# A change to a kernel

A Trainium2 kernel in raw Bass. Each change is traced through the code before it is run; then its result is given, and at the end why.

## The inputs

From the reference program:

~~~python
D_MODEL = 1024
BATCH = 1
SEQ = 1024
DEPTH = 1
DEC_BATCH = 8
DEC_SEQ = 1
PAST_LEN = 8192
PAGE_SIZE = 128
D_MIX = D_MODEL
ATTN_WIDTH = D_MIX // 2
S5_WIDTH = D_MIX - ATTN_WIDTH
HEAD_DIM = 64
V_DIM = 2 * HEAD_DIM
N_HEADS = ATTN_WIDTH // V_DIM
ROT_DIM = HEAD_DIM // 4
ROPE_THETA = 500000.0
Q_BLOCK = 128
S5_GROUP = 16
S5_GROUPS = S5_WIDTH // S5_GROUP
S5_STATE = 64
N_GROUPS_MOE = 4
EXP_PER_GROUP = 8
N_EXPERTS = N_GROUPS_MOE * EXP_PER_GROUP
TOP_K_IN_GROUP = 2
D_EXPERT = D_MODEL // 4
PROJ_COLS = 2 * N_HEADS * HEAD_DIM * 2 + N_HEADS * V_DIM + S5_WIDTH
EPS = 1e-5
NEG_INF = -1e30
kernel_name = "hymba_diffattn_s5_hmoe_step"
~~~

The reference program's inputs, by name, type and shape:

~~~text
x_prompt: float32 [1, 1024, 1024]
x_sample: float32 [8, 1, 1024]
cache_k: float32 [1, 640, 128, 8, 64]
cache_v: float32 [1, 640, 128, 4, 128]
state_s5_re: float32 [1, 8, 32, 64]
state_s5_im: float32 [1, 8, 32, 64]
page_table: int32 [8, 64]
ln1_g: float32 [1, 1024]
w_in: float32 [1, 1024, 2048]
lambda_q1: float32 [1, 64]
lambda_k1: float32 [1, 64]
lambda_q2: float32 [1, 64]
lambda_k2: float32 [1, 64]
subln_g: float32 [1, 128]
s5_a_re: float32 [1, 32, 64]
s5_a_im: float32 [1, 32, 64]
s5_log_dt: float32 [1, 32]
s5_b_re: float32 [1, 32, 64, 16]
s5_b_im: float32 [1, 32, 64, 16]
s5_c_re: float32 [1, 32, 16, 64]
s5_c_im: float32 [1, 32, 16, 64]
s5_d: float32 [1, 512]
w_glu: float32 [1, 512, 512]
b_glu: float32 [1, 512]
w_out: float32 [1, 1024, 1024]
ln2_g: float32 [1, 1024]
w_router_group: float32 [1, 1024, 4]
b_router_group: float32 [1, 4]
w_router_expert: float32 [1, 4, 1024, 8]
b_router_expert: float32 [1, 4, 8]
w_gate: float32 [1, 32, 1024, 256]
w_up: float32 [1, 32, 1024, 256]
w_down: float32 [1, 32, 256, 1024]
ln_f_g: float32 [1024]
~~~

## The kernel

This version passes the check below. Parts that the changes do not touch are left out, as marked.

~~~python
import numpy as np
import concourse.bass as bass
from concourse import mybir
from contextlib import ExitStack
SEQ, NB, D = 1024, 8, 1024
TT = SEQ + NB
KD = D // 128
NT = SEQ // 128
H, HD, VD = 4, 64, 128
QKW = 2 * H * HD
PROJ = 4 * QKW
NPAGE, PG = 64, 128
# ... lines 13 to 16 left out
NROT = 8
G5, W5, P5 = 32, 16, 64
NP5 = G5 // 2
CH = 8
NC = SEQ // CH
NE, EG, NG = 32, 8, 4
DE = D // 4
# ... lines 24 to 30 stand in the diff
GELU_C = float(np.sqrt(2.0 / np.pi))
C_ID, C_ONE, C_UP, C_MASK = 0, 128, 256, 384
C_SUM = 512
C_NEG = 640
# ... lines 35 to 38 left out
def make_plan():
# ... lines 40 to 44 left out
    pro = [(9.85, ("u", s)) for s in range(NT)]
    pend = None
    for i in range(NT):
# ... lines 48 to 51 left out
        pro += [(1.5, ("qt", i))]
        for h in range(H):
            pro += [(2 + .6 * (i + 1), ("s", i, h))]
            if pend is not None:
# ... lines 56 to 64 stand in the diff
        pro += [(8.2, ("out", i, 0)), (8.2, ("out", i, 1))] + ([(4, ("ht", i - 1))] if i else [])
    total, wsum = sum(c for c, _ in pro), sum(w for w, _ in dec)
    plan, t, n, due = [("stats",), ("dqkv",), ("dprep",)], 0.0, 0, 0.0
    for c, x in pro:
# ... lines 69 to 92 left out
def hymba_step(nc, io):
    f32, i32, u32 = mybir.dt.float32, mybir.dt.int32, mybir.dt.uint32
    ALU, ACT, AX = mybir.AluOpType, mybir.ActivationFunctionType, mybir.AxisListType.X
    MUL, ADD, SUB, MAX, MIN = ALU.mult, ALU.add, ALU.subtract, ALU.max, ALU.min
    PLAN = make_plan()
    USE = {}
    for unit in PLAN:
# ... lines 100 to 102 left out
    for unit in PLAN:
        if unit[0] in ("stats", "dout", "ht") or (unit[0] == "av" and unit[2] == H - 1):
            POW[unit] = len(POW)
    ctx = ExitStack()
    with ctx:
        def sb(name, shape, dt=f32):
            return ctx.enter_context(nc.sbuf_tensor(name, shape, dt))
        def sem(name):
            return ctx.enter_context(nc.semaphore(name))
        consts = sb("consts", [128, C_END])
        ident, ones = consts[:, C_ID:C_ID + 128], consts[:, C_ONE:C_ONE + 128]
# ... lines 114 to 119 left out
        xm = sb("xm", [128, KD, TT])
        ring = sb("ring", [128, RING, 512])
        dvu = sb("dvu", [NB, 2 * QKW])
# ... lines 123 to 136 left out
        rtf = rt[:, :, :, :].rearrange("p a b c -> p (a b c)")
        def region(base, size, pat=None, /, **kw):
            v = arena[:, base:base + size]
            return v if pat is None else v.rearrange(pat, **kw)
# ... lines 141 to 153 left out
        PT5 = region(4608, 4096, "p (m j q) -> p m j q", m=2, j=NP5)
        PB = region(8704, 4096, "p (m j s h) -> p m j s h", m=2, j=NP5, s=CH)
        U = region(8704, 4608, "p (g c) -> p g c", g=G5)
        Hs = region(13312, 4640, "p (m j c) -> p m j c", m=2, j=NP5)
        Ksb = region(17952, 4096, "p (g q) -> p g q", g=G5)
        Z = region(17952, 4096, "p (g s h) -> p g s h", g=G5, s=CH)[0:2 * NB]
        Bt = region(13312, 4096, "p (m j s h) -> p m j s h", m=2, j=NP5, s=CH)
        yT = region(17952, 4 * TT, "p (k n) -> p k n", k=4)
        usb = region(22080, 4096, "p (s n) -> p s n", s=CH)
        par = region(26176, 48, "p (a j) -> p a j", a=3)
        bc = region(26224, 1024, "p (a m j h) -> p a m j h", a=2, m=2, j=NP5)
# ... lines 165 to 176 stand in the diff
        h2 = region(17408, 2048, "p (s n) -> p s n", s=2)
        h2T = region(19456, 2048, "p (s k n) -> p s k n", s=2, k=KD)
        wr = sb("wr", [128, KD, 36])
# ... lines 180 to 186 stand in the diff
        wts = sb("wts", [128, 2, NT + 1])
        plan_t = sb("plan_t", [1, MAXT + 2], i32)
        R = [region(b, 9 * 128, "p (t n) -> p t n", t=9) for b in (21504, 22656)]
        TO = [region(b, 9 * MAXT, "p (t n) -> p t n", t=9) for b in (23808, 24240)]
# ... lines 191 to 207 left out
        ps_full = [sem(f"ps_full{i}") for i in range(3)]
        ps_free = [sem(f"ps_free{i}") for i in range(3)]
        s_cst, s_lamv, s_lam = sem("s_cst"), sem("s_lamv"), sem("s_lam")
        s_wk = [sem(f"s_wk{k}") for k in range(KD)]
        s_xk = [sem(f"s_xk{k}") for k in range(KD)]
        s_pg = [sem(f"s_pg{k}") for k in range(RING // GRP)]
        s_pgfree = sem("s_pgfree")
        s_tab = sem("s_tab")
        s_sq, s_sqread, s_xg, s_rstd = sem("s_sq"), sem("s_sqread"), sem("s_xg"), sem("s_rstd")
        s_dq, s_drope, s_dst, s_qbd = sem("s_dq"), sem("s_drope"), sem("s_dst"), sem("s_qbd")
        s_u = sem("s_u")
        s_qk, s_v, s_rope, s_kst, s_qkT = sem("s_qk"), sem("s_v"), sem("s_rope"), sem("s_kst"), sem("s_qkT")
        s_vst = sem("s_vst")
        s_mx, s_exp, s_comb, s_ATs, s_att = sem("s_mx"), sem("s_exp"), sem("s_comb"), sem("s_ATs"), sem("s_att")
        s_ms, s_rs = sem("s_ms"), sem("s_rs")
        s_mix = sem("s_mix")
        s_score, s_evac, s_nk, s_m1, s_mT, s_mrep, s_mb, s_nb, s_pexp = (sem(x) for x in (
            "s_score", "s_evac", "s_nk", "s_m1", "s_mT", "s_mrep", "s_mb", "s_nb", "s_pexp"))
# ... lines 226 to 241 stand in the diff
        m_st = [sem(f"m_st{n}") for n in range(2)]
        m_T, m_hT, m_gu, m_th, m_he, m_heT, m_heS, m_y, m_ys = (sem(x) for x in (
            "m_T", "m_hT", "m_gu", "m_th", "m_he", "m_heT", "m_heS", "m_y", "m_ys"))
        s_stored = sem("s_stored")
        s_row, s_col = sem("s_row"), sem("s_col")
        s_zero, s_zst = sem("s_zero"), sem("s_zst")
        f_g = [sem(f"f_g{n}") for n in range(NT + 1)]
        f_gf, f_x, f_sq, f_ms, f_rs, f_out, f_st, f_sc = (sem(x) for x in (
            "f_gf", "f_x", "f_sq", "f_ms", "f_rs", "f_out", "f_st", "f_sc"))
        def slot(*key):
            return W[USE[key] % 3]
        def filled(*key):
            return ps_full[USE[key] % 3], USE[key] // 3 + 1
# ... lines 255 to 263 left out
        def _(sp):
            sp.dma_start(ptab[:, :], io["page_table"]).then_inc(s_tab, 16)
            for k in range(KD):
                sp.dma_start(xm[:, k, :], io["xT"][k, :, :]).then_inc(s_xk[k], 16)
# ... lines 268 to 296 left out
            for i in range(NT + 1):
                sp.wait_ge(f_out, i + 1)
                if i < NT:
                    sp.dma_start(io["y_p"][i, :, :], x1[:, i, :]).then_inc(f_st, 16)
                else:
                    sp.dma_start(io["y_s"], x1[0:NB, NT, :]).then_inc(f_st, 16)
            sp.wait_ge(f_st, 16 * (NT + 1))
        @block.gpsimd
        def _(gp):
# ... lines 306 to 312 stand in the diff
            gp.dma_start(lamv[:, :, :], io["lamv"].partition_broadcast(128)).then_inc(s_lamv, 16)
            def stats():
                gp.memset(qpad[:, :, :, :], 0.0).then_inc(s_qbd, 1)
                gp.wait_ge(s_cst, 112)
# ... lines 317 to 322 left out
            def root(x, key):
                gp.wait_ge(s_ms, POW[key] + 1)
                gp.tensor_tensor(x, x, consts[:, C_NH:C_NH + 1].to_broadcast(list(x.shape)), ALU.pow).then_inc(s_rs, 1)
# ... lines 326 to 330 left out
            def dqkv():
                gp.wait_ge(s_drope, 1)
                gp.dma_start(io["v_s"], dvu[:, 0:QKW]).then_inc(s_dst, 16)
                gp.wait_ge(s_drope, 1)
                gp.dma_start(io["k_s"], qk[0:NB, QKW:2 * QKW]).then_inc(s_dst, 16)
            def u(s):
                gp.wait_ge(s_u, s + 1)
                gp.dma_start(io["u_scratch"][:, s, :], qk[:, QKW * (s % 2):QKW * (s % 2) + QKW]).then_inc(s_ust[s % 2], 16)
            def qt(i):
                gp.wait_ge(s_rope, i + 1)
                gp.dma_start(io["k_p"][i, :, :], qk[:, QKW:2 * QKW]).then_inc(s_kst, 16)
                gp.wait_ge(s_v, i + 1)
                gp.dma_start(io["v_p"][i, :, :], V[:, i, :]).then_inc(s_vst, 16)
            def s5a():
                gp.wait_ge(*filled("oT", NT - 1))
                gp.wait_ge(s_kst, 16 * NT)
                gp.wait_ge(s_vst, 16 * NT)
                for n in range(2):
# ... lines 349 to 358 stand in the diff
                gp.wait_ge(*filled("U", 7))
# ... lines 360 to 380 stand in the diff
                gp.wait_ge(s_scan, 1)
                gp.dma_start(io["h_p"].rearrange("m p j -> p m j"), hp).then_inc(s_fx, 16)
                gp.dma_start(io["h_s"].rearrange("m p j b -> p m j b"), hs8).then_inc(s_fx, 16)
            def s5y(n):
                if n == 7:
                    gp.wait_ge(*filled("Y", 7))
                    gp.dma_start(wglu, io["w_glu"]).then_inc(s_wl, 16)
                    gp.dma_start(wout, io["w_out"]).then_inc(s_wo, 16)
            def x1_():
                gp.wait_ge(*filled("z", 4))
                gp.wait_ge(s_mix2, 5)
                for i in range(NT):
                    gp.dma_start(x1[:, i, :], io["x_p"][i, :, :]).then_inc(s_x1, 16)
                gp.dma_start(x1[0:NB, NT, :], io["x_s"]).then_inc(s_x1, 16)
            def ht(i):
                root(st[:, 28 + i % 2:29 + i % 2], ("ht", i))
# ... lines 397 to 403 stand in the diff
                    todo[unit[0]](*unit[1:])
            def gather(q, v):
                gp.tensor_copy(idc[:, v % 2:v % 2 + 1], ids[:, bass.ds(4 * q + v, 1)])
# ... lines 407 to 414 left out
            gp.dma_start(lnf, io["ln_f_g"].partition_broadcast(128)).then_inc(f_gf, 16)
# ... lines 416 to 430 left out
            def gain(i):
                r = 128 if i < NT else NB
                gp.wait_ge(f_sc, i + 1)
                gp.tensor_tensor(x1[0:r, i, :], x1[0:r, i, :], lnf[0:r, :], MUL).then_inc(f_out, 1)
# ... lines 435 to 446 left out
            gp.wait_ge(s_fx, 32)
# ... lines 448 to 453 left out
        def _(act):
# ... lines 455 to 466 left out
            def u(s):
# ... lines 468 to 474 left out
                act.activation(qk[:, QKW * (s % 2):QKW * (s % 2) + QKW], slot("u", s)[:, 0:QKW], ACT.Copy,
                               scale=rstd[:, NT + s:NT + s + 1]).then_inc(s_u, 1)
                act.drain().then_inc(free_sem("u", s), 1)
            def qk_(i, n):
# ... lines 479 to 487 left out
                act.activation(qk, slot("qk", i)[:, :], ACT.Copy,
                               scale=rstd[:, i:i + 1]).then_inc(s_qk, 1)
                act.drain().then_inc(free_sem("qk", i), 1)
            def v(i):
                act.wait_ge(*filled("v", i))
                act.activation(V[:, i, :], slot("v", i)[:, 0:QKW], ACT.Copy,
                               scale=rstd[:, i:i + 1]).then_inc(s_v, 1)
                act.drain().then_inc(free_sem("v", i), 1)
            def qt(i):
                act.wait_ge(*filled("qkT", i))
                src = slot("qkT", i)[:, :].rearrange("p (a h n) -> p a h n", a=2, h=H)
# ... lines 499 to 515 left out
            def av(i, h):
                n, w = H * i + h, 128 * (i + 1)
                act.wait_ge(*filled("AT", i, h))
                act.activation(P[:, n % 2, 1, 0:w], slot("AT", i, h)[:, 0:w], ACT.Copy).then_inc(s_ATs, 1)
# ... lines 520 to 527 left out
            def K(b, t, g):
# ... lines 529 to 533 left out
                act.activation(sall[:, t, 256 * g:256 * g + 256], (SC, OD)[g][:, 0:256],
                               ACT.Copy).then_inc(s_evac, 1)
# ... lines 536 to 552 left out
            def s5a():
                act.wait_ge(s_ld5, 32)
                act.activation(sm5[:, 0, :], par[:, 2, :], ACT.Exp).then_inc(s_act5, 1)
# ... lines 556 to 570 stand in the diff
            def s5k():
                act.wait_ge(*filled("U", 7))
                for n in range(4):
                    act.wait_ge(*filled("k", n))
                    evac("k", n, Ksb[:, 8 * n:8 * n + 8, :].rearrange("p (j e) q -> p e j q", e=2),
                         slot("k", n)[:, :].rearrange("p (e j q) -> p e j q", e=2, j=4), s_ks)
            def s5u(n):
                act.wait_ge(*filled("pt", 3))
                act.wait_ge(*filled("U", n))
                act.activation(U[:, 4 * n:4 * n + 4, 0:NC],
                               slot("U", n)[:, 0:512].rearrange("p (g c) -> p g c", g=4), ACT.Copy)
                evac("U", n, U[:, 4 * n:4 * n + 4, NC:NC + 16],
                     slot("U", n)[:, 512:576].rearrange("p (g c) -> p g c", g=4), s_Us)
            def s5x(n):
                act.wait_ge(*filled("X", n))
# ... lines 586 to 598 stand in the diff
                if n == 0:
                    act.wait_ge(s_Td, 16 * CH)
                if n < 4:
# ... lines 602 to 609 left out
                act.drain().then_inc(s_yT, 1)
            def glu(n):
                act.wait_ge(*filled("z", n))
                if n >= 2:
                    act.wait_ge(s_mix2, n - 1)
# ... lines 615 to 622 left out
                act.drain().then_inc(s_zt, 1)
            def ht(i):
# ... lines 625 to 628 left out
                    act.wait_ge(*filled("hT", i - 2))
                act.activation(h2[0:r, i % 2, :], x1[0:r, i, :], ACT.Square,
                               accum_out=st[0:r, 28 + i % 2:29 + i % 2]).then_inc(s_sq2, 1)
# ... lines 632 to 638 stand in the diff
            todo = {"stats": stats, "dqkv": dqkv, "u": u, "qk": qk_, "v": v, "qt": qt, "s": s, "av": av,
                    "ot": ot, "m3": m3, "K": K, "pt": pt, **later}
            for unit in PLAN:
                if unit[0] in todo:
# ... lines 643 to 647 left out
            def turned(q, v):
                act.wait_ge(m_heT, 4 * q + (v + 1))
                act.activation(heT_[v % 2], (SC, OD)[v % 2][:, 0:256], ACT.Copy, scale=0.5).then_inc(m_heS, 1)
            def store(q, v, first=False):
# ... lines 652 to 654 left out
                act.activation(yb[v % 2], W[1][:, :], ACT.Copy).then_inc(m_ys, 1)
                act.wait_ge(m_ys, 4 * q + (v + 1))
                act.dma_start(io["y_scratch"][bass.ds(512 * q + 128 * v, 128), :], yb[v % 2]).then_inc(m_st[v % 2], 16)
            def step(q, v, first=False, last=False):
                turned(q, v)
                if not (last and v == 3):
                    tanh(q, v + 1)
                store(q, v, first)
# ... lines 663 to 676 left out
            def by_rstd(i):
                r = 128 if i < NT else NB
                act.wait_ge(f_rs, i + 1)
                act.activation(x1[0:r, i, :], x1[0:r, i, :], ACT.Copy, scale=st[0:r, i:i + 1]).then_inc(f_sc, 1)
# ... lines 681 to 688 left out
        def _(dve):
# ... lines 690 to 694 left out
            def rotate(x, rows, tile):
                v = x.rearrange("p (g d) -> p g d", d=HD)
                x1, x2 = v[:, :, 0:NROT], v[:, :, NROT:2 * NROT]
# ... lines 698 to 753 left out
            def dprep():
                dve.wait_ge(s_qbd, 1)
                dve.wait_ge(*filled("dqt"))
                src = slot("dqt")[:, 0:2 * H * NB].rearrange("p (a h b) -> p a h b", a=2, h=H)
# ... lines 758 to 858 left out
            def cmul(out, a, b, t, neg_im=False):
                dve.tensor_tensor(out[0], a[0], b[0], MUL)
                dve.tensor_tensor(t[0], a[1], b[1], MUL)
                dve.tensor_tensor(out[1], a[0], b[1], MUL)
                dve.tensor_tensor(t[1], a[1], b[0], MUL)
                dve.drain()
                dve.tensor_tensor(out[0], out[0], t[0], SUB)
                if neg_im:
                    dve.scalar_tensor_tensor(out[1], out[1], -1.0, t[1], MUL, SUB)
                else:
                    dve.tensor_tensor(out[1], out[1], t[1], ADD)
                dve.drain()
            def s5a():
# ... lines 872 to 891 left out
                dve.drain().then_inc(s_dve5, 1)
                dve.wait_ge(s_act5, 3)
# ... lines 894 to 916 left out
                full = [128, NP5, W5]
# ... lines 918 to 922 left out
                B = (bc[:, 0, 0, :, :], bc[:, 0, 1, :, :])
                cmul(B, (t0[2], t0[3]), f, t0[0:2])
                full = [128, NP5, CH, W5]
# ... lines 926 to 929 left out
                dve.drain().then_inc(s_dve5, 1)
                full = [128, NP5, CH + 1, W5]
                t2 = [region(13312 + 2304 * m, 2304, "p (j k h) -> p j k h", j=NP5, k=CH + 1) for m in range(2)]
                cmul((CLr, CLn), [bc[:, 1, m, :, :].unsqueeze(2).to_broadcast(full) for m in range(2)],
                     [Lp[:, m, :, :].rearrange("p k j -> p j k").unsqueeze(3).to_broadcast(full) for m in range(2)],
                     t2, neg_im=True)
# ... lines 936 to 1019 stand in the diff
                    dve.wait_ge(*filled("Y", 7))
                dve.wait_ge(s_zt, n + 1)
                t = tmp5[:, 1024 * (n % 2):1024 * (n % 2) + 1024]
# ... lines 1023 to 1030 left out
                dve.drain().then_inc(s_mix2, 1)
            def out_(i, a):
# ... lines 1033 to 1035 left out
                dve.wait_ge(s_x1, 16 * (NT + 1))
# ... lines 1037 to 1045 left out
            def ht(i):
# ... lines 1047 to 1070 left out
            over, incl, B, zero = (rtf[:, 64 + 32 * a:96 + 32 * a] for a in range(4))
            big, cmp_ = region(25568, 288), region(25856, 512)
            f9, gtop, gsum, t1, t2 = (small(T9) for _ in range(5))
# ... lines 1074 to 1079 left out
            def choose(lo, hi):
# ... lines 1081 to 1129 left out
            def route():
# ... lines 1131 to 1195 left out
                dve.tensor_scalar(te[:, MAXT:MAXT + 1], te[:, MAXT:MAXT + 1], float(NE // 4), None, ADD)
                dve.drain()
                dve.tensor_copy(plan_t[:, :], te)
                dve.wait_ge(*filled("ids"))
# ... lines 1200 to 1207 stand in the diff
                if unit[0] in todo:
                    todo[unit[0]](*unit[1:])
            def scale(q, v):
                dve.wait_ge(m_T, 4 * q + (v + 1))
                dve.tensor_tensor(hgT[v % 2], W[0][:, :].rearrange("p (k n) -> p k n", k=KD),
                                  colw[:, KD:2 * KD].unsqueeze(2).to_broadcast([128, KD, 128]), MUL).then_inc(m_hT, 1)
# ... lines 1214 to 1252 left out
        def _(pe):
            def mm(out, lhsT, rhs, first=True, last=True, **kw):
                return pe.matmul(out, lhsT, rhs, start=first, stop=last, **kw)
            def stats():
# ... lines 1257 to 1267 left out
                for t in range(2 * NT + 1):
                    cols = (sumrow[:, 128 * t:128 * t + 128] if t < NT else
                            sumrow[:, t - NT:SEQ:CH] if t < 2 * NT else sumrow[:, SEQ:TT])
                    last = mm(OD[0:(NB if t == 2 * NT else 128), t:t + 1], cols, ones[0:1, 0:1], True, True,
                              skip_group_check=True)
# ... lines 1273 to 1373 left out
            def pt(b):
# ... lines 1375 to 1384 left out
                mm(lP, consts[:, C_SUM:C_SUM + 128], mrow[:, 2:3]).then_inc(s_lP, 1)
            def Vv(b, r, g):
# ... lines 1387 to 1389 left out
                for j in range(GRP):
                    t, q, c = j // 2, j % 2, j % 4
                    blk = sall[:, r, 256 * g + 128 * q:256 * g + 128 * q + 128]
                    last = mm(SC[32 * c:32 * c + 32, :], blk[:, 32 * t:32 * t + 32], ring[:, GRP * g + j, :],
                              r == 0 and g == 0 and j < 4, r == TURNS - 1 and g == 1 and j >= 4 and c > 0,
                              skip_group_check=True)
                last.then_inc(s_pgfree, 1)
                if r == TURNS - 1 and g == 1:
                    mm(SC[0:32, :], ptn[:, 0:32], dvu[:, 0:QKW], False, True, skip_group_check=True).then_inc(s_pv, 1)
# ... lines 1399 to 1408 left out
            def s5pt():
                pe.wait_ge(s_dve5, 2)
# ... lines 1411 to 1417 left out
            def s5k():
                pe.wait_ge(s_dve5, 3)
                for n in range(4):
                    vacant(pe, "k", n)
                    for q in range(8):
                        j, e = divmod(8 * n + q, 2)
                        p = slice(64 * e, 64 * e + 64)
                        for m, C in enumerate((CLr, CLn)):
                            c = 512 * e + 128 * (q // 2)
                            last = mm(slot("k", n)[:, c:c + 128],
                                      Bt[p, m, j, :, :].rearrange("p s h -> p (s h)"),
                                      C[p, j, 0:CH, :].rearrange("p s h -> p (s h)"), m == 0, m == 1)
# ... lines 1430 to 1440 stand in the diff
            def s5x(n):
                pe.wait_ge(s_pt5, 4)
                pe.wait_ge(s_Us, min(n + 1, 8))
                vacant(pe, "X", n)
                for q in range(2):
# ... lines 1446 to 1453 stand in the diff
                    pe.wait_ge(s_scan, 1)
                    pe.wait_ge(s_Td, 16 * CH)
                vacant(pe, "Y", n)
                for q in range(4):
                    g = 4 * n + q
                    j, e = divmod(g, 2)
# ... lines 1460 to 1467 stand in the diff
                        last = mm(out, Hs[p, 1, j, c0:c1], CLn[p, j, k0 + 1:k1 + 1, :].rearrange("p s h -> p (s h)"),
# ... lines 1469 to 1475 stand in the diff
                        s, k = 2 * n + q // 4, q % 4
                        last = pe.transpose(slot("yT", n)[:, 128 * q:128 * q + 128], usb[:, s, 128 * k:128 * k + 128],
                                            ident)
# ... lines 1479 to 1483 left out
            def glu(n):
                pe.wait_ge(s_yT, 5)
                pe.wait_ge(s_wl, 16)
# ... lines 1487 to 1498 left out
            def out_(i, a):
                if a == 0:
                    pe.wait_ge(s_wo, 16)
                    pe.wait_ge(s_mix, NT)
                    pe.wait_ge(s_mix2, 5)
# ... lines 1504 to 1516 left out
            def ht(i):
# ... lines 1518 to 1529 left out
            def route():
# ... lines 1531 to 1533 left out
                mm(rank, consts[:, C_UP:C_UP + 128], OHs.rearrange("p t e -> p (t e)"), True, False,
                   skip_group_check=True)
# ... lines 1536 to 1547 left out
            later = {"s5pt": s5pt, "s5k": s5k, "s5u": s5u, "s5x": s5x, "s5y": s5y, "s5t": s5t, "glu": glu,
# ... lines 1549 to 1584 left out
            def step(q, v, first=False, last=False):
                turn_he(q, v)
                if not (last and v == 3):
                    gate_up(q, v + 1)
                if not (last and v >= 2):
                    turn(q, v + 2)
                down(q, v, first)
# ... lines 1592 to 1631 left out
def layout(x):
    xp, xs = x["x_prompt"][0], x["x_sample"][:, 0]
    xall = np.concatenate([xp, xs], 0)
    w_in = x["w_in"][0].reshape(KD, 128, PROJ)
    colw = np.zeros((128, 3 * KD), np.float32)
    colw[:, 0:KD] = x["ln1_g"][0].reshape(KD, 128).T
    colw[:, KD:2 * KD] = x["ln2_g"][0].reshape(KD, 128).T
# ... lines 1639 to 1644 stand in the diff
                            pairs(np.repeat(x["s5_log_dt"][0][:, None], P5, 1))], 1),
        "s5_bc": np.stack([np.stack([pairs(x["s5_b_re"][0]), pairs(x["s5_b_im"][0])], 1),
# ... lines 1647 to 1653 stand in the diff
        .reshape(KD, 128, 36).transpose(1, 0, 2),
        "b_r": np.concatenate([x["b_router_group"][0], x["b_router_expert"][0].reshape(NE)]),
        "w_gu": np.concatenate([x["w_gate"][0], x["w_up"][0]], 2).reshape(NE, KD, 128, 2 * DE).transpose(0, 2, 1, 3),
        "w_dn": x["w_down"][0].reshape(NE, 2, 128, D).transpose(0, 2, 1, 3), "ln_f_g": x["ln_f_g"],
# ... lines 1658 to 1673 left out
    io = {k[3:]: nc.dram_tensor(k, v.shape, mybir.dt.from_np(v.dtype), kind="ExternalInput").ap()
          for k, v in arrays.items()}
    for k, shape in OUTS.items():
        io[k] = nc.dram_tensor(f"out_{k}", shape, mybir.dt.float32, kind="ExternalOutput").ap()
    for k, shape in SCRATCH.items():
        io[k] = nc.dram_tensor(k, shape, mybir.dt.float32, kind="Internal").ap()
# ... lines 1680 to 1689 left out
~~~

## The check

Each version is built for the chip and then run in the instruction-level simulator with its race detector on. The run must end, and the outputs must be finite and agree with the reference within bounds. A version can fail by a data race, a semaphore race, a deadlock, NaN or inf, wrong values, a read of memory that it has not written, or a refusal by the build. The simulator fills memory that was never written with NaN and refuses most reads of bytes that still belong to an earlier tile. The race detector takes semaphore waits and drains, with what follows from them, as order. Queue order serves between TensorE's matmuls and transposes, except in the row-tile case below; on another engine it does not order a compute instruction's write after an earlier compute instruction's read, whatever the distance. It also counts as data races, when nothing orders them, two engines on one PSUM bank and 32-partition quadrant, reads included; two matmuls from different row tiles of one tiling mode into one bank and quadrant; and two Pool instructions in which different Q7 cores both read or both write the same 16 partitions, the cores being counted from each operand's start partition. A wait on an engine's compute instruction covers its earlier compute instructions. Most reads of SBUF or PSUM bytes last written under another tensor's name are refused, padding included.

## Change 1, to the kernel above

~~~diff
--- before.py
+++ after.py
@@ -24,7 +24,7 @@
 MAXT = 48
 SLOTS = MAXT * 128
 EPS = 1e-5
-SETUP, SCAN, GELU, LOAD = 31.35, 13, 15.04, 9.32
+SETUP, SCAN, LOAD = 31.35, 9, 9.32
 NEG = -1e30
 LINIT = 0.8 - 0.6
 MAGIC = 12582912.0
@@ -56,9 +56,11 @@
                 pro += [(1 + .5 * (i + 1), ("av",) + pend)]
             pend = (i, h)
     pro += [(4, ("av",) + pend), (.6, ("ot", NT - 1))]
-    pro += [(SETUP, ("s5a",)), (5, ("s5pt",))] + [(.5, ("s5u", n)) for n in range(8)]
-    pro += [(28, ("s5k",))] + [(1.4, ("s5x", n)) for n in range(8)] + [(SCAN, ("s5h", n)) for n in range(4)]
-    pro += [(3, ("s5y", n)) for n in range(8)] + [(GELU, ("s5g", n)) for n in range(3)]
+    pro += [(SETUP, ("s5a",)), (.5, ("s5e",)), (5, ("s5pt",))] + [(.5, ("s5u", n)) for n in range(8)]
+    pro += [(14, ("s5k",))] + [(1.4, ("s5x", n)) for n in range(8)] + [(SCAN, ("s5h", n)) for n in range(4)]
+    for n in range(8):
+        pro += [(3, ("s5y", n))] + ([(.5, ("s5g", n - 1))] if n else [])
+    pro += [(2, ("s5g", 7)), (2, ("s5g", 8))]
     pro += [(.7, ("s5t", n)) for n in range(5)] + [(7, ("glu", n)) for n in range(4)] + [(5, ("glu", 4))]
     pro += [(LOAD, ("x1",))]
     for i in range(NT):
@@ -165,12 +167,13 @@
         Lp = region(27248, 288, "p (m k j) -> p m k j", m=2, k=CH + 1)
         LpR = region(27536, 256, "p (m j s) -> p m j s", m=2, j=NP5)
         sm5 = region(27792, 320, "p (a j) -> p a j", a=20)
+        tmp5 = region(4608, 4096)
+        tq = [tmp5[:, 512 * k:512 * k + 512].rearrange("p (e c) -> p e c", e=2) for k in range(3)]
         hs8 = rtf[:, 0:256].rearrange("p (m j b) -> p m j b", m=2, j=NP5)
         hp = rtf[:, 256:288].rearrange("p (m j) -> p m j", m=2)
         T5 = xm[:, 4:8, :].rearrange("p k n -> p (k n)")[:, 0:4096].rearrange("p (g q) -> p g q", g=G5)
-        ug = T5.rearrange("p g (s h) -> p g s h", s=CH)
-        tmp5 = region(4608, 4096)
-        tmp5b = region(17952, 4096)
+        uin = xm[:, 4:8, :].rearrange("p k n -> p (k n)")[:, 0:4096].rearrange("p (s g h) -> p g s h", s=CH, g=G5)
+        E = region(22080, 4096, "p (m j c) -> p m j c", m=2, j=NP5)
         wglu = region(0, 2048, "p (k n) -> p k n", k=4)
         x1 = region(0, (NT + 1) * D, "p (t n) -> p t n", t=NT + 1)
         wout = region(9216, KD * D, "p (k n) -> p k n", k=KD)
@@ -180,7 +183,7 @@
         br = sb("br", [128, 36])
         logit = sb("logit", [128, NT + 1, 36])
         bglu = sb("bglu", [128, 4])
-        dskip = sb("dskip", [128, QKW])
+        ddiag = sb("ddiag", [128, G5, W5])
         ids = sb("ids", [128, MAXT], u32)
         idc = sb("idc", [128, 2], u32)
         rows = sb("rows", [128, 2, NT + 1], u32)
@@ -226,16 +229,16 @@
         s_l, s_lP, s_ptw, s_pv, s_o4, s_aP, s_ad, s_ad2, s_dmix = (sem(x) for x in (
             "s_l", "s_lP", "s_ptw", "s_pv", "s_o4", "s_aP", "s_ad", "s_ad2", "s_dmix"))
         s_ust = [sem(f"s_ust{n}") for n in range(2)]
-        s_dve5, s_act5, s_ld5, s_u5, s_Td, s_Tz, s_h0 = (sem(x) for x in (
-            "s_dve5", "s_act5", "s_ld5", "s_u5", "s_Td", "s_Tz", "s_h0"))
+        s_dve5, s_act5, s_ld5, s_u5, s_Td, s_Tz, s_h0, s_dk = (sem(x) for x in (
+            "s_dve5", "s_act5", "s_ld5", "s_u5", "s_Td", "s_Tz", "s_h0", "s_dk"))
         s_z, s_pt5, s_ks, s_Us, s_Xs, s_scan = (sem(x) for x in (
             "s_z", "s_pt5", "s_ks", "s_Us", "s_Xs", "s_scan"))
-        s_du, s_th, s_g5, s_yT, s_zt, s_mix2, s_wl, s_wo, s_x1 = (sem(x) for x in (
-            "s_du", "s_th", "s_g5", "s_yT", "s_zt", "s_mix2", "s_wl", "s_wo", "s_x1"))
+        s_sqy, s_ysm, s_gx, s_th, s_g5, s_yT, s_zt, s_mix2, s_wl, s_wo, s_x1 = (sem(x) for x in (
+            "s_sqy", "s_ysm", "s_gx", "s_th", "s_g5", "s_yT", "s_zt", "s_mix2", "s_wl", "s_wo", "s_x1"))
         s_xo, s_sq2, s_h2, s_h2T = (sem(x) for x in (
             "s_xo", "s_sq2", "s_h2", "s_h2T"))
         s_hst = [sem(f"s_hst{n}") for n in range(2)]
-        s_fx, s_ug = sem("s_fx"), sem("s_ug")
+        s_fx = sem("s_fx")
         s_rexp, s_rex2, s_oh, s_lst, s_route = (sem(x) for x in ("s_rexp", "s_rex2", "s_oh", "s_lst", "s_route"))
         m_w = [sem(f"m_w{n}") for n in range(4)]
         m_hg = [sem(f"m_hg{n}") for n in range(2)]
@@ -306,7 +309,7 @@
             gp.dma_start(consts[:, :], io["consts"]).then_inc(s_cst, 16)
             gp.dma_start(colw[:, :], io["colw"]).then_inc(s_cst, 16)
             gp.dma_start(rope[:, :, :], io["rope"]).then_inc(s_cst, 16)
-            gp.dma_start(dskip[:, :], io["dskip"].partition_broadcast(128)).then_inc(s_cst, 16)
+            gp.dma_start(ddiag[:, :, :], io["ddiag"]).then_inc(s_cst, 16)
             gp.dma_start(br[:, :], io["b_r"].partition_broadcast(128)).then_inc(s_cst, 16)
             gp.dma_start(wr[:, :, :], io["w_r"]).then_inc(s_cst, 16)
             gp.dma_start(bglu[:, :], io["b_glu"]).then_inc(s_cst, 16)
@@ -349,10 +352,11 @@
                     gp.wait_ge(s_ust[n], 16 * (CH // 2))
                 gp.dma_start(par, io["s5_par"]).then_inc(s_ld5, 16)
                 gp.dma_start(bc, io["s5_bc"]).then_inc(s_ld5, 16)
-                gp.dma_start(usb, io["u_scratch"]).then_inc(s_u5, 16)
+                gp.dma_start(uin.rearrange("p g s h -> p s g h"),
+                             io["u_scratch"].rearrange("p s (g h) -> p s g h", g=G5)).then_inc(s_u5, 16)
                 gp.memset(Z, 0.0).then_inc(s_z, 1)
                 gp.wait_ge(s_z, 1)
-                for a, s in ((0, 0), (1, CH - 1)):
+                for a, s in ((0, CH - 1), (1, 0)):
                     gp.dma_start(Z[NB * a:NB * a + NB, :, s, :],
                                  dvu[:, QKW:2 * QKW].rearrange("p (g h) -> p g h", g=G5)).then_inc(s_u5, 16)
             def s5k():
@@ -360,21 +364,13 @@
                 gp.memset(T5, 0.0).then_inc(s_Tz, 1)
                 gp.wait_ge(*filled("k", 3))
                 gp.memset(Hs[:, :, :, 0:1], 0.0).then_inc(s_Tz, 1)
-                gp.wait_ge(s_ks, 4)
+                for m in range(2):
+                    gp.dma_start(Hs[:, m, :, NC + 1 + NB:NC + 1 + 2 * NB], io["s5_h0"][m, :, :, :]).then_inc(s_h0, 16)
+                gp.wait_ge(s_dk, 1)
                 gp.wait_ge(s_Tz, 2)
                 for s in range(CH):
                     gp.dma_start(T5[16 * s:16 * s + 16, :, 16 * s:128], Ksb[16 * s:16 * s + 16, :, 0:128 - 16 * s])\
                         .then_inc(s_Td, 16)
-            def s5x(n):
-                if n == 7:
-                    gp.wait_ge(s_Us, 8)
-                    gp.wait_ge(s_cst, 112)
-                    gp.tensor_tensor(usb, usb, dskip[:, :].unsqueeze(1).to_broadcast([128, CH, QKW]), MUL)
-                    gp.tensor_tensor(dvu[:, QKW:2 * QKW], dvu[:, QKW:2 * QKW], dskip[0:NB, :], MUL)
-                    gp.drain().then_inc(s_du, 1)
-                    gp.wait_ge(s_Xs, 8)
-                    for m in range(2):
-                        gp.dma_start(Hs[:, m, :, NC + 1:NC + 1 + NB], io["s5_h0"][m, :, :, :]).then_inc(s_h0, 16)
             def s5h(n):
                 if n < 3:
                     return
@@ -397,7 +393,7 @@
                 r = 128 if i < NT else NB
                 gp.wait_ge(s_h2, i + 1)
                 gp.dma_start(io["h2_scratch"][128 * i:128 * i + r, :], h2[0:r, i % 2, :]).then_inc(s_hst[i % 2], 16)
-            later = {"s5a": s5a, "s5k": s5k, "s5x": s5x, "s5h": s5h, "s5y": s5y, "x1": x1_, "ht": ht}
+            later = {"s5a": s5a, "s5k": s5k, "s5h": s5h, "s5y": s5y, "x1": x1_, "ht": ht}
             todo = {"stats": stats, "dqkv": dqkv, "qt": qt, "av": av, "dout": dout, "u": u, **later}
             for unit in PLAN:
                 if unit[0] in todo:
@@ -556,15 +552,13 @@
                 act.wait_ge(s_dve5, 1)
                 act.activation(sm5[:, 3, :], sm5[:, 1, :], ACT.Exp).then_inc(s_act5, 1)
                 act.activation(sm5[:, 6:8, :], sm5[:, 4:6, :], ACT.Sin).then_inc(s_act5, 1)
+                act.activation(sm5[:, 14, :], sm5[:, 1, :], ACT.Exp, scale=float(CH)).then_inc(s_act5, 1)
             def evac(key, n, out, src, sem_, scale=1.0):
                 act.activation(out, src, ACT.Copy, scale=scale)
                 act.drain().then_inc(free_sem(key, n), 1)
                 act.drain().then_inc(sem_, 1)
             def s5pt():
                 flat = PT5.rearrange("p m j q -> p (m j q)")
-                act.wait_ge(s_u5, 48)
-                act.activation(ug, usb.rearrange("p s (g h) -> p g s h", g=G5), ACT.Copy)
-                act.drain().then_inc(s_ug, 1)
                 for n in range(4):
                     act.wait_ge(*filled("pt", n))
                     evac("pt", n, flat[:, 1024 * n:1024 * n + 1024], slot("pt", n)[:, :], s_pt5)
@@ -586,13 +580,23 @@
                 if n == 0:
                     act.wait_ge(s_Tz, 2)
                 for j in range(2):
-                    act.activation(Hs[:, :, 2 * n + j, 1:145],
-                                   slot("X", n)[:, 512 * j:512 * j + 288].rearrange("p (m c) -> p m c", m=2), ACT.Copy)
+                    act.activation(Hs[:, :, 2 * n + j, 1:1 + NC + NB],
+                                   slot("X", n)[:, 512 * j:512 * j + 288].rearrange("p (m c) -> p m c", m=2)
+                                   [:, :, 0:NC + NB], ACT.Copy)
                 act.drain().then_inc(free_sem("X", n), 1)
                 act.drain().then_inc(s_Xs, 1)
+            def s5y(n):
+                act.wait_ge(*filled("Y", n))
+                if n >= 3:
+                    act.wait_ge(s_th, n - 2)
+                act.activation(tq[n % 3], slot("Y", n)[:, :].rearrange("p (e c) -> p e c", e=2)[:, :, 0:256], ACT.Square,
+                               scale=float(np.sqrt(0.044715))).then_inc(s_sqy, 1)
+                act.activation(dvu[:, QKW + 64 * n:QKW + 64 * n + 64].rearrange("p (j e h) -> p e j h", j=2, e=2),
+                               slot("Y", n)[0:NB, :].rearrange("p (e c) -> p e c", e=2)[:, :, 256:288]
+                               .rearrange("p e (j h) -> p e j h", j=2), ACT.Copy).then_inc(s_ysm, 1)
             def s5g(n):
-                act.wait_ge(s_th, 2 * n + 1)
-                t = tmp5[0:NB, 0:512] if n == 2 else tmp5[:, 2048 * (n % 2):2048 * (n % 2) + 2048]
+                act.wait_ge(s_gx, n + 1)
+                t = tmp5[0:NB, 2048:2560] if n == 8 else tq[n % 3]
                 act.activation(t, t, ACT.Tanh, scale=GELU_C).then_inc(s_g5, 1)
             def s5t(n):
                 act.wait_ge(*filled("yT", n))
@@ -632,7 +636,7 @@
             def choose(lo, hi):
                 act.wait_ge(s_rexp, 1 + lo // NT)
                 act.activation(rtf[:, 5 * lo:5 * hi], rtf[:, 5 * lo:5 * hi], ACT.Exp).then_inc(s_rex2, 1)
-            later = {"s5a": s5a, "s5pt": s5pt, "s5k": s5k, "s5u": s5u, "s5x": s5x, "s5g": s5g, "s5t": s5t,
+            later = {"s5a": s5a, "s5pt": s5pt, "s5k": s5k, "s5u": s5u, "s5x": s5x, "s5y": s5y, "s5g": s5g, "s5t": s5t,
                      "glu": glu, "ht": ht, "choose": choose}
             act.wait_ge(s_lam, 1)
             act.activation(lamt[:, 2:4], lamt[:, 0:2], ACT.Exp).then_inc(s_lam, 1)
@@ -936,84 +940,114 @@
                 for m in range(2):
                     dve.tensor_copy(Bt[:, m, :, :, :], B[m].unsqueeze(2).to_broadcast([128, NP5, CH, W5]))
                 dve.drain().then_inc(s_dve5, 1)
+            def s5e():
+                v = [sm5[:, a, :] for a in range(20)]
+                t2 = (v[16], v[17])
+                def unit(z):
+                    dve.tensor_tensor(v[16], z[0], z[0], MUL)
+                    dve.tensor_tensor(v[17], z[1], z[1], MUL)
+                    dve.drain()
+                    dve.tensor_tensor(v[16], v[16], v[17], ADD)
+                    dve.drain()
+                    dve.tensor_scalar(v[16], v[16], -0.5, 1.5, MUL, ADD)
+                    dve.drain()
+                    dve.tensor_tensor(z[0], z[0], v[16], MUL)
+                    dve.tensor_tensor(z[1], z[1], v[16], MUL)
+                    dve.drain()
+                a, b = (v[7], v[6]), (v[18], v[19])
+                unit(a)
+                for _ in range(3):
+                    cmul(b, a, a, t2)
+                    unit(b)
+                    a, b = b, a
+                dve.memset(E[:, 0, :, 0:1], 1.0)
+                dve.memset(E[:, 1, :, 0:1], 0.0)
+                dve.drain()
+                for k in range(7):
+                    n = 1 << k
+                    pj = min(NP5, 256 // n)
+                    for j in range(0, NP5, pj):
+                        full = [128, pj, n]
+                        cmul([E[:, m, j:j + pj, n:2 * n] for m in range(2)], [E[:, m, j:j + pj, 0:n] for m in range(2)],
+                             [x[:, j:j + pj].unsqueeze(2).to_broadcast(full) for x in a],
+                             [rtf[:, 256 * m:256 * m + pj * n].rearrange("p (j c) -> p j c", j=pj) for m in range(2)])
+                    if k < 6:
+                        cmul(b, a, a, t2)
+                        unit(b)
+                        a, b = b, a
+            def s5k():
+                dve.wait_ge(s_ks, 4)
+                dve.tensor_tensor(Ksb[:, :, 0:W5], Ksb[:, :, 0:W5], ddiag[:, :, :], ADD).then_inc(s_dk, 1)
             def s5h(n):
-                Q = [tmp5b[:, 128 * m:128 * m + 128].rearrange("p (k j) -> p k j", k=8) for m in range(2)]
-                Hb = [Hs[:, m, :, 1:1 + NC].rearrange("p j (b k) -> p j b k", k=8) for m in range(2)]
-                w = [tmp5[:, 256 * a:256 * a + 256].rearrange("p (j b) -> p j b", j=NP5) for a in range(4)]
-                def step(dst, src, q, w):
-                    dve.tensor_tensor(w[0], src[0], q[0], MUL)
-                    dve.tensor_tensor(w[1], src[1], q[1], MUL)
-                    dve.tensor_tensor(w[2], src[1], q[0], MUL)
-                    dve.tensor_tensor(w[3], src[0], q[1], MUL)
-                    dve.drain()
-                    dve.tensor_tensor(w[0], w[0], w[1], SUB)
-                    dve.tensor_tensor(w[2], w[2], w[3], ADD)
-                    dve.drain()
-                    dve.tensor_tensor(dst[0], dst[0], w[0], ADD)
-                    dve.tensor_tensor(dst[1], dst[1], w[2], ADD)
-                    dve.drain()
+                A, B = (tmp5[:, 2048 * m:2048 * m + 2048].rearrange("p (j c) -> p j c", j=NP5) for m in range(2))
+                X = [Hs[:, m, :, 1:1 + NC] for m in range(2)]
                 if n == 0:
                     dve.wait_ge(s_Xs, 8)
                     dve.wait_ge(s_h0, 32)
                     t = [tmp5[:, 128 * a:128 * a + 128].rearrange("p (j b) -> p j b", j=NP5) for a in range(2)]
                     full = [128, NP5, NB]
-                    cmul((hs8[:, 0, :, :], hs8[:, 1, :, :]), [Hs[:, m, :, NC + 1:NC + 1 + NB] for m in range(2)],
+                    cmul((hs8[:, 0, :, :], hs8[:, 1, :, :]),
+                         [Hs[:, m, :, NC + 1 + NB:NC + 1 + 2 * NB] for m in range(2)],
                          [Lp[:, m, 1, :].unsqueeze(2).to_broadcast(full) for m in range(2)], t)
                     for m in range(2):
-                        dve.tensor_tensor(hs8[:, m, :, :], hs8[:, m, :, :], Hs[:, m, :, NC + 1 + NB:NC + 1 + 2 * NB],
-                                          ADD)
-                    dve.drain()
-                    dve.wait_ge(s_Td, 16 * CH)
-                    t = (sm5[:, 16, :], sm5[:, 17, :])
-                    for m in range(2):
-                        dve.tensor_copy(Q[m][:, 0, :], Lp[:, m, CH, :])
-                    dve.drain()
-                    for k in range(1, 8):
-                        cmul([q[:, k, :] for q in Q], [q[:, k - 1, :] for q in Q], [q[:, 0, :] for q in Q], t)
+                        dve.tensor_tensor(hs8[:, m, :, :], hs8[:, m, :, :], Hs[:, m, :, NC + 1:NC + 1 + NB], ADD)
+                    dve.drain()
                 elif n == 1:
-                    full = [128, NP5, 16]
-                    for k in range(1, 8):
-                        step([h[:, :, :, k] for h in Hb], [h[:, :, :, k - 1] for h in Hb],
-                             [q[:, 0, :].unsqueeze(2).to_broadcast(full) for q in Q], w)
+                    dve.tensor_tensor(A, X[0], E[:, 0, :, :], MUL)
+                    dve.tensor_tensor(B, X[1], E[:, 0, :, :], MUL)
+                    dve.drain()
+                    dve.tensor_tensor(X[0], X[0], E[:, 1, :, :], MUL)
+                    dve.tensor_tensor(X[1], X[1], E[:, 1, :, :], MUL)
+                    dve.drain()
+                    dve.tensor_tensor(X[1], A, X[1], ADD)
+                    dve.tensor_tensor(X[0], B, X[0], SUB)
+                    dve.drain()
                 elif n == 2:
-                    for b in range(1, 16):
-                        step([h[:, :, b, 7] for h in Hb], [h[:, :, b - 1, 7] for h in Hb], [q[:, 7, :] for q in Q],
-                             [x[:, :, 0] for x in w])
+                    dve.wait_ge(s_act5, 4)
+                    for j in range(NP5):
+                        decay = sm5[:, 14, j:j + 1].to_broadcast([128, NC])
+                        dve.tensor_tensor_scan(A[:, j, :], decay, X[1][:, j, :], 0.0, MUL, ADD)
+                        dve.tensor_tensor_scan(B[:, j, :], decay, X[0][:, j, :], 0.0, MUL, ADD)
+                    dve.drain()
                 else:
-                    full = [128, NP5, 15]
-                    for k in range(7):
-                        step([h[:, :, 1:16, k] for h in Hb], [h[:, :, 0:15, 7] for h in Hb],
-                             [q[:, k, :].unsqueeze(2).to_broadcast(full) for q in Q], [x[:, :, 0:15] for x in w])
+                    dve.tensor_tensor(X[0], A, E[:, 0, :, :], MUL)
+                    dve.tensor_tensor(X[1], A, E[:, 1, :, :], MUL)
+                    dve.drain()
+                    dve.tensor_tensor(A, B, E[:, 1, :, :], MUL)
+                    dve.tensor_tensor(B, B, E[:, 0, :, :], MUL)
+                    dve.drain()
+                    dve.tensor_tensor(X[0], X[0], A, SUB)
+                    dve.tensor_tensor(X[1], X[1], B, ADD)
+                    dve.drain()
                     dve.tensor_copy(hp, Hs[:, :, :, NC])
                     dve.drain().then_inc(s_scan, 1)
             def s5y(n):
-                if n == 0:
-                    dve.wait_ge(s_du, 1)
-                dve.wait_ge(*filled("Y", n))
-                out = usb[:, :, 64 * n:64 * n + 64].rearrange("p s (g h) -> p g s h", g=4)
+                dve.wait_ge(s_sqy, n + 1)
+                dve.scalar_tensor_tensor(tq[n % 3], tq[n % 3], 1.0,
+                                         slot("Y", n)[:, :].rearrange("p (e c) -> p e c", e=2)[:, :, 0:256], ADD, MUL)\
+                    .then_inc(s_gx, 1)
+            def s5g(n):
+                if n == 8:
+                    x, t = dvu[:, QKW:2 * QKW], tmp5[0:NB, 2048:2560]
+                    dve.wait_ge(s_ysm, 8)
+                    dve.tensor_tensor(t, x, x, MUL)
+                    dve.drain()
+                    dve.tensor_scalar(t, t, 0.044715, 1.0, MUL, ADD)
+                    dve.drain()
+                    dve.tensor_tensor(t, t, x, MUL).then_inc(s_gx, 1)
+                    dve.wait_ge(s_g5, 9)
+                    dve.scalar_tensor_tensor(x, t, 1.0, x, ADD, MUL)
+                    dve.drain().then_inc(s_th, 1)
+                    return
+                dve.wait_ge(s_g5, n + 1)
                 for g in range(4):
-                    dve.tensor_tensor(out[:, g, :, :], out[:, g, :, :],
-                                      slot("Y", n)[:, 512 * (g % 2) + 128 * (g // 2):512 * (g % 2) + 128 * (g // 2) + 128]
-                                      .rearrange("p (s h) -> p s h", s=CH), ADD)
-                o = dvu[:, QKW + 64 * n:QKW + 64 * n + 64].rearrange("p (j e h) -> p e j h", j=2, e=2)
-                dve.tensor_tensor(o, o, slot("Y", n)[0:NB, :].rearrange("p (e c) -> p e c", e=2)[:, :, 256:288]
-                                  .rearrange("p e (j h) -> p e j h", j=2), ADD)
+                    a, j = g % 2, g // 2
+                    dve.scalar_tensor_tensor(usb[:, :, 64 * n + 16 * g:64 * n + 16 * g + 16],
+                                             tq[n % 3][:, a, 128 * j:128 * j + 128].rearrange("p (s h) -> p s h", s=CH), 1.0,
+                                             slot("Y", n)[:, 512 * a + 128 * j:512 * a + 128 * j + 128]
+                                             .rearrange("p (s h) -> p s h", s=CH), ADD, MUL)
+                dve.wait_ge(s_ysm, n + 1)
                 dve.drain().then_inc(free_sem("Y", n), 1)
-            def s5g(n):
-                if n == 2:
-                    x, t = dvu[:, QKW:2 * QKW], tmp5[0:NB, 0:512]
-                    dve.wait_ge(s_th, 2)
-                else:
-                    x = usb[:, 4 * n:4 * n + 4, :].rearrange("p s n -> p (s n)")
-                    t = tmp5[:, 2048 * n:2048 * n + 2048]
-                dve.tensor_tensor(t, x, x, MUL)
-                dve.drain()
-                dve.tensor_scalar(t, t, 0.044715, 1.0, MUL, ADD)
-                dve.drain()
-                dve.tensor_tensor(t, t, x, MUL)
-                dve.drain().then_inc(s_th, 1)
-                dve.wait_ge(s_g5, n + 1)
-                dve.scalar_tensor_tensor(x, t, 1.0, x, ADD, MUL)
                 dve.drain().then_inc(s_th, 1)
             def glu(n):
                 if n == 0:
@@ -1200,8 +1234,8 @@
                 dve.tensor_copy(ids[:, :], slot("ids")[:, 0:MAXT])
                 dve.drain().then_inc(free_sem("ids"), 1)
                 dve.drain().then_inc(s_route, 1)
-            later = {"s5a": s5a, "s5h": s5h, "s5y": s5y, "s5g": s5g, "glu": glu, "out": out_, "ht": ht,
-                     "route": route, "choose": choose}
+            later = {"s5a": s5a, "s5e": s5e, "s5k": s5k, "s5h": s5h, "s5y": s5y, "s5g": s5g, "glu": glu, "out": out_,
+                     "ht": ht, "route": route, "choose": choose}
             todo = {"stats": stats, "dqkv": dqkv, "dprep": dprep, "v": v, "s": s, "av": av,
                     "m1": m1, "m2": m2, "m3": m3, "pt": pt, "ov": ov, "dout": dout, **later}
             for unit in PLAN:
@@ -1430,11 +1464,11 @@
                     last.then_inc(full_sem("k", n), 1)
             def s5u(n):
                 if n == 0:
-                    pe.wait_ge(s_ug, 1)
+                    pe.wait_ge(s_u5, 48)
                 vacant(pe, "U", n)
                 for q in range(4):
                     g = 4 * n + q
-                    pe.transpose(slot("U", n)[:, 128 * q:128 * q + 128], ug[:, g, :, :].rearrange("p s h -> p (s h)"), ident)
+                    pe.transpose(slot("U", n)[:, 128 * q:128 * q + 128], uin[:, g, :, :], ident)
                     last = pe.transpose(slot("U", n)[:, 512 + 16 * q:512 + 16 * q + 16],
                                         Z[:, g, :, :].rearrange("p s h -> p (s h)"), ident[0:16, 0:16])
                 last.then_inc(full_sem("U", n), 1)
@@ -1446,8 +1480,9 @@
                     j = 2 * n + q
                     for m in range(2):
                         for e in range(2):
-                            last = mm(slot("X", n)[64 * e:64 * e + 64, 512 * q + 144 * m:512 * q + 144 * m + 144],
-                                      PT5[:, m, j, 64 * e:64 * e + 64], U[:, 2 * j + e, :], skip_group_check=True)
+                            last = mm(slot("X", n)[64 * e:64 * e + 64, 512 * q + 144 * m:512 * q + 144 * m + NC + NB],
+                                      PT5[:, m, j, 64 * e:64 * e + 64], U[:, 2 * j + e, 0:NC + NB],
+                                      skip_group_check=True)
                 last.then_inc(full_sem("X", n), 1)
             def s5y(n):
                 if n == 0:
@@ -1460,8 +1495,8 @@
                     p = slice(64 * e, 64 * e + 64)
                     o, o2 = 512 * e + 128 * (q // 2), 512 * e + 256 + 16 * (q // 2)
                     for out, c0, c1, k0, k1 in ((slot("Y", n)[:, o:o + 128], 0, NC, 0, CH),
-                                                (slot("Y", n)[0:NB, o2:o2 + 16], NC + 1, NC + 1 + NB, 0, 1)):
-                        Uc = U[:, g, 0:NC] if c0 == 0 else U[:, g, NC:NC + NB]
+                                                (slot("Y", n)[0:NB, o2:o2 + 16], NC + 1 + NB, NC + 1 + 2 * NB, 0, 1)):
+                        Uc = U[:, g, 0:NC] if c0 == 0 else U[:, g, NC + NB:NC + 2 * NB]
                         mm(out, Uc, T5[:, g, 16 * k0:16 * k1], True, False, skip_group_check=True)
                         mm(out, Hs[p, 0, j, c0:c1], CLr[p, j, k0 + 1:k1 + 1, :].rearrange("p s h -> p (s h)"),
                            False, False, skip_group_check=True)
@@ -1469,7 +1504,7 @@
                                   False, True, skip_group_check=True)
                 last.then_inc(full_sem("Y", n), 1)
             def s5t(n):
-                pe.wait_ge(s_th, 2 * (n // 2 + 1))
+                pe.wait_ge(s_th, 8 if n < 4 else 9)
                 vacant(pe, "yT", n)
                 if n < 4:
                     for q in range(8):
@@ -1639,6 +1674,9 @@
     colw[:, 2 * KD] = x["subln_g"][0]
     lam = np.stack([x[f"lambda_{n}"][0] for n in ("q1", "k1", "q2", "k2")])
     consts, rope = constants()
+    ddiag = np.zeros((CH, W5, G5, W5), np.float32)
+    ddiag[:, np.arange(W5), :, np.arange(W5)] = x["s5_d"][0].reshape(G5, W5).T[:, None, :]
+    ddiag = ddiag.reshape(128, G5, W5)
     return {
         "consts": consts, "rope": rope, "colw": colw, "lamv": lam,
         "s5_par": np.stack([pairs(x["s5_a_re"][0]), pairs(x["s5_a_im"][0]),
@@ -1647,7 +1685,7 @@
                            np.stack([pairs(x["s5_c_re"][0].transpose(0, 2, 1)),
                                      pairs(x["s5_c_im"][0].transpose(0, 2, 1))], 1)], 1),
         "s5_h0": np.stack([pairs(x[f"state_s5_{n}"][0].transpose(1, 2, 0)) for n in ("re", "im")]),
-        "dskip": x["s5_d"][0], "w_glu": x["w_glu"][0].reshape(4, 128, QKW).transpose(1, 0, 2),
+        "ddiag": ddiag, "w_glu": x["w_glu"][0].reshape(4, 128, QKW).transpose(1, 0, 2),
         "b_glu": x["b_glu"][0].reshape(4, 128).T, "w_out": x["w_out"][0].reshape(KD, 128, D).transpose(1, 0, 2),
         "w_r": np.concatenate([x["w_router_group"][0],
                                x["w_router_expert"][0].transpose(1, 0, 2).reshape(D, NE)], 1)
~~~

### Trace

1. The hunks, in order:
- Constants: `GELU` goes and `SCAN` is 9.
- Plan: new unit `s5e`; `s5y` and `s5g` interleave; `s5g` has nine trips.
- Views: `tq` is three 512-column parts of `tmp5`; `uin` lies in `xm`; `E` lies over `usb` at 22080.
- `ddiag` replaces `dskip`, 512 columns each.
- Semaphores: `s_dk`, `s_sqy`, `s_ysm`, `s_gx` are new; `s_du`, `s_ug` go.
- Pool: u is loaded into `uin`; the Z rows swap; `s5_h0` is loaded in `s5k`; `s5x` goes.
- Activation: fourth `s_act5` step into `sm5[:, 14]`; X evacuation narrowed to 136 columns; new `s5y`; `s5g` per trip.
- DVE: new `s5e` and `s5k`; rewritten `s5h`, `s5y`, `s5g`.
- PE: transposes read `uin`; X is 136 wide; Y takes the other columns; `s5t` waits 8 or 9.
- Host: `ddiag`.

2. Plan order. The loop gives y0, y1, g0, y2, g1, ..., y7, g6, then g7, g8. On Activation, `s5y(3)` waits `s_th` >= 1, which DVE `s5g(0)` raises, and that waits `s_g5` >= 1 from Activation `s5g(0)`, placed before `s5y(3)`. In the middle, `s5y(5)` waits 3, from g2. Last, `s5y(7)` waits 5, from g4. No cycle there. PE Y(3) needs the slot released by g0, which needs only Y(0). Closed by `if n >= 3: act.wait_ge(s_th, n - 2)`.

3. `uin`. Are the old `xm` contents still being read when the DMA lands? Pool waits `filled("oT", NT - 1)` first, a late PE instruction that covers PE's earlier projections. PE then waits `s_u5` 48 = 16 + 2 × 16. `gp.memset(T5, 0.0)` follows `filled("U", 7)`, so the transposes have read. The operand `uin[:, g, :, :]` is [128, 8, 16] with a step of 512 between s values; partitions come from dim 0 and the later dims are element steps, as the Trainium skill's SBUF page demands. Whether the builder takes a three-dimensional transpose input beside a flat output is not shown.

4. Decode columns. Z block 0 now sits at s = 7, so U columns 128..135 give X = B·u, evacuated to Hs 129..136. h0 lies at Hs 137..144, 2 DMAs, `s_h0` 32. `hs8` is Lp[1]·h0 + Hs[129:137]. Y takes Hs 137:145 (h0) and U 136:144 (s = 0), against T5 columns 0:16. These agree. The h0 load follows `filled("k", 3)`, so `Bt` beneath has been read.

5. `ddiag`. The two separated index arrays give shape (16, 8, 32), and the right side is (16, 1, 32), so it broadcasts. Row (s, h) gets D at column h. DVE adds it to lag 0 of `Ksb` after `s_ks` 4; Pool copies to T5 after `s_dk` 1. The count of start-up DMAs stays at seven, 112. Closed on value and order.

6. `s5e`. k = 0 writes E column 1 with u; k = 3 writes 8..15; k = 6 has n = 64, pj = 4, and writes 64..127. Scratch is at most pj·n = 256 columns per half, so `rtf` needs 512; its shape is left out. Three squarings take the angle to 8 steps, and `unit` drains between dependent steps. `E` shares bytes with `usb`, whose first write is now DVE `s5g(0)`, after the drained `s5h(3)`. Whether `sm5[:, 14]`, 6 and 7 are otherwise used in DVE `s5a` is in left-out lines.

7. `s5h`. Trip 1 forms A = X0·E0, B = X1·E0, drains, scales X in place, drains, then X1 = A + X1·E1 (real) and X0 = B − X0·E1 (imaginary). That is X times the conjugate of E. Trip 2 scans real into A and imaginary into B after `s_act5` 4. Trip 3 multiplies back by E: X0·… − A gives A·E0 − B·E1, and the other gives A·E1 + B·E0. Before B is overwritten a drain stands after its earlier reads. Closed.

8. Y evacuation, first trip. Slot Y(0) is one `W` tile of 1024 fp32 columns, thus two PSUM banks of 512. Activation waits `filled("Y", 0)` and issues two instructions. The first squares columns 0:256 of each half into `tq[0]` with `.then_inc(s_sqy, 1)`. The second reads `slot("Y", n)[0:NB, :]` columns 256:288 of each half into `dvu`, with `.then_inc(s_ysm, 1)`. It touches both banks in quadrant 0.

9. DVE `s5y(0)` does `dve.wait_ge(s_sqy, n + 1)` and reads `slot("Y", n)` columns 0:256 of each half, all 128 partitions: the same two banks, quadrant 0 included. Does that wait cover the small Activation copy? `s_sqy` = 1 is raised by the Square, which precedes the copy, so it covers nothing after it. Is there another order? DVE waits `s_ysm` only in `s5g(n)`, after its four reads, before the release. In the other direction, Activation has no wait between the Square and the copy. So the ScalarE copy and the VectorE read are unordered on the same bank and quadrant. The different columns give no protection: the Trainium skill's PSUM page says that reads against reads in one bank × quadrant collide, disjoint columns included.

10. Could DVE `s5g(n)` be ordered? It waits `s_g5` n + 1, raised by Activation `s5g(n)`, which comes after the copy of trip n in Activation's order, so that later read is covered. The `s5y` read is not. Trips 4 (`s_sqy` 5) and 7 (`s_sqy` 8) have the same shape; every trip repeats it.

11. Remaining places. `tq[n % 3]` reuse at trip 3 is guarded by `s_th` 1. Trip 8 uses tmp5 2048:2560, clear of `tq` at 0:1536; it waits `s_ysm` 8 before reading dvu. `s5t` waits 8 for usb, 9 for dvu. `s_gx` runs to 9 and `s_g5` to 9. These close.

12. Weighing. The only fault certain from the printed lines is the PSUM conflict in `s5y`: the Activation copy for `s_ysm` against the DVE `scalar_tensor_tensor` gated by `s_sqy` alone. It holds whatever the schedule, since no wait relates the two. A refusal over the strided transpose input, or a clash over `sm5[:, 14]`, is only possible and rests on unseen lines. The forecast is a data race on slot Y(0).

Verdict before the run: it fails with a data race (chance of passing: 5 in 100).

### Result

The version was refused by the build.

~~~text
AssertionError: matmul: the stationary operand (lhsT) lowers to [[8256, 128], [512, 8], [1, 16]], which must be a [K, M] pattern with exactly one free dimension (got 3 dims including the partition dim); slice or rearrange lhsT so its free dims merge (the compiler back end: "RHS AP can only have one free dimension")
  line 1718, in kernel: hymba_step(nc, io)
  line 1286, in hymba_step: @block.tensor
  line 1590, in _: todo[unit[0]](*unit[1:])
  line 1471, in s5u: pe.transpose(slot("U", n)[:, 128 * q:128 * q + 128], uin[:, g, :, :], ident)
~~~

## Trying a fix

The refusal concerns `pe.transpose` in `s5u`: its input `uin[:, g, :, :]` is the stationary operand. `uin` views `xm` as `(s g h)`, so for one g the eight s values stand G5·W5 = 512 elements apart: free dims [512, 8] and [1, 16]. They merge only if the s step is 16; [8256, 128] is the partition dim. The `uin` definition sets this off. The repair must store (s, h) contiguously per g, as `T5` does, still loading by DMA without the deleted copy. Reordering inside the DMA does so; one load per s keeps three dims, like the Z loads. Eight loads plus two Z loads raise `s_u5` to 160. Step 9's bank conflict is also real: `s5y` on DVE needs `s_ysm` before its read.

~~~diff
--- before.py
+++ after.py
@@ -173,5 +173,5 @@
         hp = rtf[:, 256:288].rearrange("p (m j) -> p m j", m=2)
         T5 = xm[:, 4:8, :].rearrange("p k n -> p (k n)")[:, 0:4096].rearrange("p (g q) -> p g q", g=G5)
-        uin = xm[:, 4:8, :].rearrange("p k n -> p (k n)")[:, 0:4096].rearrange("p (s g h) -> p g s h", s=CH, g=G5)
+        uin = T5.rearrange("p g (s h) -> p g s h", s=CH)
         E = region(22080, 4096, "p (m j c) -> p m j c", m=2, j=NP5)
         wglu = region(0, 2048, "p (k n) -> p k n", k=4)
@@ -353,6 +353,7 @@
                 gp.dma_start(par, io["s5_par"]).then_inc(s_ld5, 16)
                 gp.dma_start(bc, io["s5_bc"]).then_inc(s_ld5, 16)
-                gp.dma_start(uin.rearrange("p g s h -> p s g h"),
-                             io["u_scratch"].rearrange("p s (g h) -> p s g h", g=G5)).then_inc(s_u5, 16)
+                for s in range(CH):
+                    gp.dma_start(uin[:, :, s, :],
+                                 io["u_scratch"][:, s, :].rearrange("p (g h) -> p g h", g=G5)).then_inc(s_u5, 16)
                 gp.memset(Z, 0.0).then_inc(s_z, 1)
                 gp.wait_ge(s_z, 1)
@@ -1024,4 +1025,5 @@
             def s5y(n):
                 dve.wait_ge(s_sqy, n + 1)
+                dve.wait_ge(s_ysm, n + 1)
                 dve.scalar_tensor_tensor(tq[n % 3], tq[n % 3], 1.0,
                                          slot("Y", n)[:, :].rearrange("p (e c) -> p e c", e=2)[:, :, 0:256], ADD, MUL)\
@@ -1465,9 +1467,10 @@
             def s5u(n):
                 if n == 0:
-                    pe.wait_ge(s_u5, 48)
+                    pe.wait_ge(s_u5, 16 * (CH + 2))
                 vacant(pe, "U", n)
                 for q in range(4):
                     g = 4 * n + q
-                    pe.transpose(slot("U", n)[:, 128 * q:128 * q + 128], uin[:, g, :, :], ident)
+                    pe.transpose(slot("U", n)[:, 128 * q:128 * q + 128],
+                                 uin[:, g, :, :].rearrange("p s h -> p (s h)"), ident)
                     last = pe.transpose(slot("U", n)[:, 512 + 16 * q:512 + 16 * q + 16],
                                         Z[:, g, :, :].rearrange("p s h -> p (s h)"), ident[0:16, 0:16])
~~~

Each transpose input is now 128 contiguous elements, and the wait counts all ten loads. `s_ysm` n + 1 puts the VectorE read after both ScalarE reads of the slot, with no cycle, since Activation's `s5y(n)` needs only `s_th` n - 2. Each load has 4096 runs of 64 bytes on the Pool queue, which likely fits. What remains is unseen: the size of `rtf`, and whether DVE `s5a` also uses `sm5` rows 6, 7 or 14. Those could bring wrong values or a race. Chance of passing: 66 in 100.

The patched version passed the check.

The pass confirms that the build takes the flattened `uin` input and that the values agree; the patched version was not run on a chip. The patch cures the refusal and keeps the load without the copy, but splits one DMA into eight with 64-byte runs. No run tested the added `s_ysm` wait alone; it makes the later one in `s5g` redundant. "needs only `s_th` n - 2" is false: `s5y(n)` on Activation also waits `filled("Y", n)`.

## Why change 1 failed

The deciding rule comes from the build's message: a stationary operand is a [K, M] pattern with exactly one free dimension. Before the change, Activation's copy into `ug` laid s and h side by side within each group of `T5`, and `.rearrange("p s h -> p (s h)")` then made them one run of 128. The change dropped both the layout and the flattening.

On a chip. The build refuses this version, so no program exists and nothing reaches a chip.

The trace in hindsight. Step 3 went wrong. It computed the step of 512 and the shape [128, 8, 16], then left the matter at "Whether the builder takes a three-dimensional transpose input beside a flat output is not shown". It tested only the partition rule, and never whether the free dims merge. The printed removed line flattened its input with `.rearrange("p s h -> p (s h)")`, which the layout of `ug` allowed. Dropping both was the clue.

Step 12 then ranked this below the PSUM conflict as "only possible", although a refusal by the build comes before any race can be seen.

Two smaller statements were false without deciding the result. Step 2 says that g0 "needs only Y(0)". On Activation and on DVE `s5y(1)` stands before `s5g(0)`, so g0 needs Y(1) as well; Y(1) has its own slot, so no cycle follows. Step 7 says that a drain stands between the earlier reads of B and its overwriting. In trip 3 `dve.tensor_tensor(A, B, E[:, 1, :, :], MUL)` reads B directly before `dve.tensor_tensor(B, B, E[:, 0, :, :], MUL)` writes it, with no drain between. The patched version keeps this pair and passed.

The conflict of steps 8 and 9, the `s_ysm` copy against the DVE read behind `s_sqy`, was never run by itself. By the printed waits it is likely real. The patched version orders the two reads with `dve.wait_ge(s_ysm, n + 1)` and passed, which fits the finding but does not prove it.

To carry over. When a change gives a PE transpose input or a matmul's `lhsT` a new view, compare the steps of that stationary operand's free dims: outside `perf_mode` DoubleRow they must merge into one, here an outer step of 16 for 16 inner elements.
